# A change to a kernel

A Trainium2 kernel in raw Bass. Each change is traced through the code before it is run; then its result is given, and at the end why.

## The inputs

From the reference program:

~~~python
D_MODEL = 1024
BATCH = 1
SEQ = 512
DEPTH = 2
GRID_W = 64
CTX_LEN = 256
NORM_EPS = 1e-6
ROPE_BASE = 10000.0
N_MOD = 6
MLA_HEADS = 8
MLA_Q_LORA = 384
MLA_KV_LORA = 256
MLA_NOPE = 64
MLA_ROPE = 32
MLA_V = 64
MLA_WIDTH = MLA_HEADS * MLA_V
MLA_SCALE = (MLA_NOPE + MLA_ROPE) ** -0.5
ATTN_Q_BLOCK = 128
POOL_WINDOWS = (2, 4, 8, 16)
POOL_GROUPS = 4
POOL_GROUP_DIM = 128
POOL_WIDTH = POOL_GROUPS * POOL_GROUP_DIM
SWA_Q_HEADS = 8
SWA_KV_HEADS = 2
SWA_HEAD_DIM = 64
SWA_WINDOW = 128
SWA_BLOCK = 128
SWA_WIDTH = SWA_Q_HEADS * SWA_HEAD_DIM
SWA_SCALE = SWA_HEAD_DIM ** -0.5
N_BRANCHES = 3
IN_SPLITS = (MLA_Q_LORA, MLA_KV_LORA, MLA_ROPE, POOL_WIDTH, SWA_Q_HEADS * SWA_HEAD_DIM, SWA_KV_HEADS * SWA_HEAD_DIM, SWA_KV_HEADS * SWA_HEAD_DIM, N_BRANCHES * D_MODEL)
IN_OFFSETS = tuple(sum(IN_SPLITS[:j]) for j in range(len(IN_SPLITS) + 1))
IN_WIDTH = IN_OFFSETS[-1]
N_EXPERTS = 64
TOP_K = 8
N_GROUPS = 8
TOPK_GROUPS = 4
D_EXPERT = 256
D_SHARED = 256
~~~

The reference program's inputs, by name, type and shape:

~~~text
x: float32 [1, 512, 1024]
c: float32 [1, 1024]
ctx: float32 [1, 256, 1024]
c_ctx: float32 [1024]
w_mod: float32 [2, 1024, 6144]
b_mod: float32 [2, 6144]
g_mix: float32 [2, 1024]
g_ffn: float32 [2, 1024]
w_in: float32 [2, 1024, 5024]
g_mla_q: float32 [2, 384]
g_mla_kv: float32 [2, 256]
w_mla_uq: float32 [2, 384, 768]
w_mla_ukv: float32 [2, 256, 1024]
w_pool: float32 [2, 4, 128, 128]
pool_scale: float32 [2, 512]
swa_sink: float32 [2, 8]
w_br_mla: float32 [2, 512, 1024]
w_br_pool: float32 [2, 512, 1024]
w_br_swa: float32 [2, 512, 1024]
w_out: float32 [2, 1024, 1024]
w_router: float32 [2, 1024, 64]
router_bias: float32 [2, 64]
w_exp_gate: float32 [2, 64, 1024, 256]
w_exp_up: float32 [2, 64, 1024, 256]
w_exp_down: float32 [2, 64, 256, 1024]
w_sh_gate: float32 [2, 1024, 256]
w_sh_up: float32 [2, 1024, 256]
w_sh_down: float32 [2, 256, 1024]
g_final: float32 [1024]
~~~

## The kernel

This version passes the check below. Parts that the changes do not touch are left out, as marked.

~~~python
from contextlib import ExitStack
import concourse.bass as bass
from concourse import mybir
F32, F32R, BF16, I32 = mybir.dt.float32, mybir.dt.float32r, mybir.dt.bfloat16, mybir.dt.int32
ALU, ACT, AX = mybir.AluOpType, mybir.ActivationFunctionType, mybir.AxisListType
P = 128
D, DEPTH, SEQ, CTX = 1024, 2, 512, 256
DK = D // P
TOK = CTX + SEQ
NT, CT = TOK // P, CTX // P
EPS = 1e-6
QL, KVL, ROPE, POOLW, SWQ, SWKV = 384, 256, 32, 512, 512, 128
OFF_CQ, OFF_CKV, OFF_U, OFF_QS, OFF_KS, OFF_G = 0, 384, 672, 1184, 1696, 1952
HEADS, NOPE, VD, HD = 8, 64, 64, 64
MLA_SCALE, SWA_SCALE = (NOPE + ROPE) ** -0.5, HD ** -0.5
PIECES = 20
HALF = [2 + 2 * k for k in range(DK)]
GATE_PANELS = 3 * (D // 256)
E, DE, TOPK, GROUPS, KEEP = 64, 256, 8, 8, 4
ROUTED = 2.5
NEG = -1e30
UW = 800
UC, UL = 8, 8 + CTX + 16
MAXB = TOK // P
TABN = 120
UNROLL = 6
DEPTH_W = 3
CHUNK = 1024
LISTN = E * MAXB
HROW = D + E
RING, SLOT = 3, 4096
NVEC = 73
V_B, V_GM, V_GF, V_PS, V_GQ, V_GKV = 0, 48, 56, 64, 68, 71
CONSTS = {}
# ... lines 35 to 39 left out
NCONST = _at
MASK, MASK2 = 640, 512
def active(l):
    return list(range(NT)) if l < DEPTH - 1 else list(range(CT, NT))
def max_blocks(l):
    return (len(active(l)) * P * TOPK + E * (P - 1)) // P
def max_turns(l):
    return -(-max_blocks(l) // UNROLL) * UNROLL
class Job:
    def __init__(self, kind, args, drain, slot, fill, count):
        self.kind, self.args, self.drain, self.slot, self.fill, self.count = kind, args, drain, slot, fill, count
def make_plan():
# ... lines 52 to 68 left out
    def modulation(l, p, *between):
        add("modr", l, p, drain="act", panel=("mod", l, p))
        for kind, args, kw in between:
            add(kind, *args, **kw)
        add("mod", l, p, drain="dve")
    rest = [(0, p) for p in range(4, 12)] + [(l, p) for l in range(1, DEPTH) for p in range(12)]
    def more_modulation(*between):
        if rest:
            modulation(*rest.pop(0), *between)
        else:
            for kind, args, kw in between:
                add(kind, *args, **kw)
# ... lines 81 to 104 left out
    for l in range(DEPTH):
        A = active(l)
# ... lines 107 to 178 left out
def build(nc, x, c, ctx, c_ctx, w_mod, b_mod, g_mix, g_ffn, w_in, g_mla_q, g_mla_kv, w_mla_uq, w_mla_ukv, w_pool,
# ... lines 180 to 182 left out
    H = nc.dram_tensor("h_rows", [TOK, HROW], F32, kind="Internal").ap()
    Y8 = nc.dram_tensor("y_rows", [TOK * TOPK, D], F32, kind="Internal").ap()
    LISTS = [nc.dram_tensor(f"slot_list{l}", [P * LISTN, 1], I32, kind="Internal").ap() for l in range(DEPTH)]
    SPARE = [nc.dram_tensor(f"spare{s}", [P, 1], I32, kind="Internal").ap() for s in range(2)]
    XS = nc.dram_tensor("x_saved", [TOK, D], F32, kind="Internal").ap()
    jobs, names, panels = make_plan()
    panel_no = {p[0]: n for n, p in enumerate(panels)}
    with ExitStack() as stack:
        def sb(name, n, dt=F32, rows=P):
            return stack.enter_context(nc.sbuf_tensor(name, [rows, n], dt))
        def sem(name):
            return stack.enter_context(nc.semaphore(name))
        start = {}
        def region(name, n):
            t = sb(name, n)
            start[name] = nc.sbuf_base - 4 * n
            return t
        XA = region("region_x", 6144)
        HT = region("region_h", 6144)
        Q = region("region_q", 6144)
        K = region("region_k", 6144)
        VY = region("region_v", 6144)
        C = region("region_c", 4608)
# ... lines 206 to 208 left out
        def cst(name, rows=P):
            a, b = CONSTS[name]
            return con[0:rows, a:b]
# ... lines 212 to 217 left out
        AB = sb("AB", DEPTH * 32)
        ssq, rstd = sb("ssq", 8), sb("rstd", 8)
        scores = sb("scores", NT * E)
        key = sb("key", 3 * E)
        over = sb("over", E * (MAXB - 1))
        best = sb("best", 8)
# ... lines 224 to 237 left out
        def split_view(name, n):
            return nc.alloc_sbuf_tensor_at(f"{name}_split", [P, n], F32R, offset=start[name])[:]
# ... lines 240 to 246 left out
        def gate_weights(n):
            if n % 2 == 0:
                return [(0, Q_r[:, 3072:5120])]
            return [(0, Q_r[:, 5120:6144]), (4, C_r[:, 3072:4096])]
        XT = XA[:].rearrange("p (t d) -> p t d", t=NT)
# ... lines 252 to 257 left out
        def modrow(l, p):
            return VY[:, 4096:4608] if (l, p) < (0, 7) else C[:, 4096:4608]
        XN = Q[:].rearrange("p (t d) -> p t d", t=NT)
        sq = XA[:, 0:3840].rearrange("p (c n) -> p c n", c=5)
        qr = XA[:, 3840:5376].rearrange("p (c n) -> p c n", c=2)
        kr = XA[0:32, 5376:6144]
        rb = Q[:, 0:1536].rearrange("p (c n) -> p c n", c=2)
        QT = Q[:].rearrange("p (h n) -> p h n", h=HEADS)
        KT = K[:].rearrange("p (h n) -> p h n", h=HEADS)
        V = VY[:, 0:3072].rearrange("p (t n) -> p t n", t=NT)
        Ym = VY[:, 3072:6144].rearrange("p (c n) -> p c n", c=4)
        cs_m = VY[:, 3072:4096].rearrange("p (a n) -> p a n", a=2)
        cs_s = VY[:, 0:1024].rearrange("p (a n) -> p a n", a=2)
        Ys = VY[:, 0:3072].rearrange("p (c n) -> p c n", c=4)
        Yp = Q[:, 0:3072].rearrange("p (c n) -> p c n", c=4)
        Y = {"m": Ym, "s": Ys}
        Pb = C[:, 0:1536].rearrange("p (a n) -> p a n", a=2)
        PTb = C[:, 1536:3072].rearrange("p (a n) -> p a n", a=2)
        ytok = C[:, 3072:4096].rearrange("p (a n) -> p a n", a=2)
        QS = Q[:, 0:3072].rearrange("p (c n) -> p c n", c=4)
        KK = Q[:, 3072:4608].rearrange("p (c n) -> p c n", c=2)
        VS = Q[:, 4608:5376].rearrange("p (t n) -> p t n", t=NT)
        KS = Q[:, 5376:6144]
        U = K[:, 0:4 * UW].rearrange("p (c n) -> p c n", c=4)
        UT = K[:, 4 * UW:6 * UW].rearrange("p (c n) -> p c n", c=2)
        MG = K[:].rearrange("p (k n) -> p k n", k=DK)
        SG = C[:, 0:1536].rearrange("p (a n) -> p a n", a=2)
        mtmp = C[:, 1536:3072].rearrange("p (a n) -> p a n", a=2)
        BC = {("A2", 0): Q[:, 0:1024], ("A2", 1): Q[:, 1024:2048], ("B2", 0): Q[:, 2048:3072],
              ("B2", 1): Q[:, 3072:4096], ("gt1", 0): Q[:, 4096:5120], ("gt1", 1): Q[:, 5120:6144]}
        BC["gt2", 0], BC["gt2", 1] = BC["gt1", 0], BC["gt1", 1]
        fb = C[:, 0:2048].rearrange("p (a n) -> p a n", a=2)
        junk = C[:, 2048:3072]
        otmp = C[:, 3072:4096]
        Wt = rt[:, 4 * E:6 * E].rearrange("p (a n) -> p a n", a=2)
        tabf = rt[0:1, 0:2 * TABN + 8]
        xg = [C[:, 0:HROW], C[:, HROW:2 * HROW], HT[:, 0:HROW]]
        s1 = C[:, 2176:2688].rearrange("p (a n) -> p a n", a=2)
        hb = C[:, 2688:3200].rearrange("p (a n) -> p a n", a=2)
# ... lines 297 to 305 left out
        def gu(w):
            return w[:, 0:4096].rearrange("p (g k n) -> p g k n", g=2, k=DK)
# ... lines 308 to 310 left out
        PS = stack.enter_context(nc.psum_tensor("ps", [P, 4096], F32))
        slot = [PS[:, 1024 * i:1024 * i + 1024] for i in range(3)]
        OB = [PS[:, 3072:3584], PS[:, 3584:4096]]
        m_gu = [PS[:, 0:512], PS[:, 512:1024]]
        m_tr, m_y = PS[:, 1024:2048], PS[:, 2048:3072]
        m_h = PS[:, 3072:3328]
        s_con, s_vec, s_mask = sem("s_con"), sem("s_vec"), sem("s_mask")
        s_vecs = [sem(f"s_vecs{l}") for l in range(DEPTH)]
        s_panel = [sem(f"s_panel{i}") for i in range(RING)]
        filled = sem("filled")
        drained = {"act": sem("drained_act"), "dve": sem("drained_dve")}
        s_x, s_xs, s_xr = sem("s_x"), sem("s_xs"), sem("s_xr")
        s_csm, s_css = sem("s_csm"), sem("s_css")
        ssq_ready, var_ready, rstd_ready, xn_ready = sem("ssq_ready"), sem("var_ready"), sem("rstd_ready"), sem("xn_ready")
        pre_ssq, pre_var, pre_rstd = sem("pre_ssq"), sem("pre_var"), sem("pre_rstd")
        rms_rec, rms_sqrt, cn_ready = sem("rms_rec"), sem("rms_sqrt"), sem("cn_ready")
        roped, rope_copied = sem("roped"), sem("rope_copied")
        max_ready, exp_ready, o_full, o_drained = sem("max_ready"), sem("exp_ready"), sem("o_full"), sem("o_drained")
        sink_sum, sink_exp = sem("sink_sum"), sem("sink_exp")
        h_high, h_low, w_high, w_low = sem("h_high"), sem("h_low"), sem("w_high"), sem("w_low")
        y_high, y_low = sem("y_high"), sem("y_low")
        piece_high, piece_low = sem("piece_high"), sem("piece_low")
        kk_ready, u_zero, pooled = sem("kk_ready"), sem("u_zero"), sem("pooled")
        x_new, f_ready, s_h = sem("x_new"), sem("f_ready"), [sem("s_h0"), sem("s_h1")]
        w_ready, s_w = sem("w_ready"), [sem("s_w0"), sem("s_w1")]
        sh_silu = sem("sh_silu")
        setup_dve, tab_ready = sem("setup_dve"), sem("tab_ready")
        s_turns = sem("s_turns")
        cT_zero = sem("cT_zero")
        s_row, sink_neg = sem("s_row"), sem("sink_neg")
        s_half_a, s_half_b = ([sem(f"s_half_{h}{i}") for i in range(NT)] for h in "ab")
        b_summed, combined, s_out = sem("b_summed"), sem("combined"), sem("s_out")
        s_gfin, fin_ready = sem("s_gfin"), sem("fin_ready")
        loops_done, layer_done = sem("loops_done"), sem("layer_done")
        L = [{n: sem(f"{n}_{l}") for n in ("wgu0", "wgu1", "wgu2", "wdn0", "wdn1", "wdn2",
                                             "gu_done", "tr_done", "hT_done", "dn_done", "silu_done", "h_ready",
                                             "x_high", "x_low", "gu_high", "gu_low",
                                             "hT_ev", "y_a", "y_b", "gat0", "gat1", "gat2",
                                             "scat0", "scat1", "listed", "list_in", "slots_ready", "in_ready", "out_ready")}
             for l in range(DEPTH)]
        s_choice, s_empty, placed = sem("s_choice"), sem("s_empty"), sem("placed")
        chain = {e: [sem(f"chain_{e}"), 0] for e in ("act", "dve", "pool")}
        def step(e, eng, ins):
            chain[e][1] += 1
            ins.then_inc(chain[e][0], 1)
            eng.wait_ge(chain[e][0], chain[e][1])
        def after(eng, *name):
            j = names[name]
            eng.wait_ge(drained[j.drain], j.count)
        def full(l, kind):
            return l < DEPTH - 1 or kind in ("ckv", "kr", "ks")
        def pview(ps, everything, rows=P):
            return ps[0:rows, :].rearrange("p (b n) -> p b n", b=2)[:, :, 0:TOK // 2] if everything else ps[0:rows, 0:SEQ]
        def sview(buf, everything):
            return buf.rearrange("p (b n) -> p b n", b=2) if everything else buf[:, CTX:TOK]
        def attn(l, br, i):
            t, h = active(l)[i // HEADS], i % HEADS
            if br == "m":
                return t, h, 0, [(0, 0, 512), (512, 512, 256)] if t >= CT else [(0, 0, CTX)]
            if t < CT:
                return t, h, 512, [(512, 0, CTX)]
            a, b = max(CT, t - 1), min(NT - 1, t + 1)
            n = (b - a + 1) * P
            return t, h, 512 - n, [(512 - n, a * P, n), (512, 0, CTX)]
        def key_tiles(l, br, i):
            return [k // P + j for _, k, n in attn(l, br, i)[3] for j in range(n // P)]
        def exp_no(l, i):
            return (HEADS * NT if l else 0) + i + 1
        def tile_no(l, br, t):
            return (2 * NT if l else 0) + (len(active(l)) if br == "s" else 0) + active(l).index(t)
        def column(l, which, s, k):
            if which in ("A1", "A2"):
                at = l * 32 + (16 if which == "A2" else 0) + 2 * k + s
                return AB[:, at:at + 1]
            at = l * 96 + 2 * (8 * {"sh1": 0, "gt1": 2, "B2": 3, "gt2": 5}[which] + k) + s
            return modT[:, at:at + 1]
        def norm_no(l, i):
            return [0, NT, 1 + NT + len(active(1))][l] + i + 1
        def roped_no(l, what):
            return 8 * l + {"k": 1, 0: 2, 1: 3, "s": 4}[what]
        def max_no(l, i):
            return (HEADS * NT if l else 0) + i + 1
        def sink_no(l, t):
            return (NT if l else 0) + active(l).index(t) + 1
        def loaded(eng, key):
            n = panel_no[key]
            per = {"merge": 2, "shgu": 2, "uq": 6, "ukv": 4, "qs_high": 0}
            loads = sum(16 * per.get(panels[i][0][0], 1) for i in range(n % RING, n + 1, RING))
            eng.wait_ge(s_panel[n % RING], loads)
            return SLOT * (n % RING)
        def split_piece(l, i):
            if i < 4:
                key, at = ("ks", l), 512 * i
            else:
                key, at = (("qs", l), 512 * (i - 4)) if i < 12 else (("u", l), 512 * (i - 12))
            at += SLOT * (panel_no[key] % RING)
            if i < 4:
                high = ring_r[:, at + 2048:at + 2560]
# ... lines 409 to 411 left out
            else:
                k = i - 12
                high = C_r[:, 512 + 512 * k:1024 + 512 * k] if k < 4 else VY_r[:, 512 * k - 1024:512 * k - 512]
            return key, at, high
        def split_now(kind, a):
            if kind == "S" and a[1] == "m" and 18 <= a[2] < 30:
                return [a[2] - 18]
            if kind in ("qs", "qsp"):
                return {1: [12, 13, 14, 15], 2: [16, 17, 18, 19]}.get(a[1], [])
            return []
        def gate_panel(l, n2, b):
            return DK // 2 * b + n2
        def gate_key(l, i):
            return "merge", l, i % (DK // 2), i // (DK // 2)
        def gate_no(n2, b, cc):
            return DK * b + 2 * n2 + cc
        def gate_args(i):
            return i % DK // 2, i // DK, i % 2
        def store_no(l, n):
            return 16 * ((NT // 2 if l else 0) + n // 2 + 1)
        block = stack.enter_context(nc.Block())
        def loop_end(eng):
            eng.drain().then_inc(loops_done, 1)
        @block.sync
        def _(sp):
# ... lines 437 to 440 left out
            def load_vectors(l):
                at = 0
                for v in (b_mod, g_mix, g_ffn, pool_scale, g_mla_q, g_mla_kv):
                    rows = v.shape[1] // P
                    sp.dma_start(layer_vecs[l][at:at + rows, :], v[l].rearrange("(k p) -> k p", p=P)).then_inc(s_vecs[l], 16)
                    at += rows
                assert at == NVEC
# ... lines 448 to 450 left out
            def kpn(w, a, b):
                return w[:, a:b].rearrange("(k p) n -> p k n", p=P)
            def panel_parts(key):
                kind, l = key[0], key[1]
                if kind == "qs_high":
                    return []
                if kind == "mod":
                    return [(0, DK, kpn(w_mod[l], 512 * key[2], 512 * key[2] + 512))]
                if kind == "cq":
                    return [(0, DK, kpn(w_in[l], OFF_CQ, OFF_CKV))]
# ... lines 461 to 477 left out
                if kind == "merge":
                    n, b = key[2], key[3]
                    g0 = OFF_G + b * D + 256 * n
                    br = (w_br_mla, w_br_pool, w_br_swa)[b]
                    return [(0, DK, kpn(w_in[l], g0, g0 + 256)), (2048, 4, kpn(br[l], 256 * n, 256 * n + 256))]
                if kind == "wo":
                    return [(0, DK, kpn(w_out[l], 512 * key[2], 512 * key[2] + 512))]
                if kind == "router":
                    return [(0, DK, kpn(w_router[l], 0, E))]
# ... lines 487 to 489 left out
            def load_panel(n):
                key, _ = panels[n]
                if n >= RING:
                    sp.wait_ge(filled, panels[n - RING][1].fill)
                for at, ks, src in panel_parts(key):
                    w = src.shape[2]
                    dst = ring[:, SLOT * (n % RING) + at:SLOT * (n % RING) + at + ks * w]
                    sp.dma_start(dst.rearrange("p (k n) -> p k n", k=ks), src).then_inc(s_panel[n % RING], 16)
            done = [0]
            def load_until(key):
                while done[0] <= panel_no[key]:
                    load_panel(done[0])
                    done[0] += 1
# ... lines 503 to 509 left out
            for l in range(DEPTH):
                A = active(l)
# ... lines 512 to 528 left out
                def load_gate_up(e, s):
                    for g, w in enumerate((w_exp_gate, w_exp_up)):
                        sp.dma_start(WSL[s][:, 2048 * g:2048 * g + 2048],
                                     w[l][bass.ds(e, 1), :, :].rearrange("e (p k) n -> (e p) (k n)", p=P))\
                            .then_inc(sl[f"wgu{s}"], 16)
                def load_down(e, s):
                    sp.dma_start(wdn[s].rearrange("p c n -> p (c n)"),
                                 w_exp_down[l][bass.ds(e, 1), :, :].rearrange("e (p c) n -> (e p) (c n)", p=P))\
                        .then_inc(sl[f"wdn{s}"], 16)
                def expert(n):
                    return sp.value_load(tab[0:1, bass.ds(n, 1)], min_val=0, max_val=E - 1)
# ... lines 540 to 563 left out
                def save(i):
                    if l < DEPTH - 1 and A[i] >= CT:
                        sp.wait_ge(combined, i + 1)
                        sp.dma_start(XS[A[i] * P:A[i] * P + P, :], XT[:, A[i], :]).then_inc(s_xs, 16)
# ... lines 568 to 585 left out
        def _(pe):
            mm = nc.tensor.matmul
            def panel(key):
                at = loaded(pe, key)
                return ring[:, at:at + SLOT]
            def chunks(buf, k, w):
                return buf[:, 0:k * w].rearrange("p (k n) -> p k n", k=k)
            def project(ps, weight, src, everything, rows=P):
                pieces = [(0, 0, TOK // 2), (512, TOK // 2, TOK // 2)] if everything else [(0, CTX, SEQ)]
                for at, tok, n in pieces:
                    for k in range(len(weight)):
                        last = mm(ps[0:rows, at:at + n], weight[k], src[k][:, tok:tok + n],
                                  start=k == 0, stop=k == len(weight) - 1)
                return last
            def project3(o, stationary, moving):
                for k, ((wh, wl), (xh, xl)) in enumerate(zip(stationary, moving)):
                    mm(o, wh, xh, start=k == 0, stop=False)
                    mm(o, wh, xl, start=False, stop=False)
                    last = mm(o, wl, xh, start=False, stop=k == len(stationary) - 1)
                return last
            def rows2(tok, n):
                return [(h_hi[:, k, tok:tok + n], h_lo[:, k, tok:tok + n]) for k in range(DK)]
            def weights2(l, what, col, n):
                i0, per = {"ks": (0, 2), "qs": (4, 1), "u": (12, 1)}[what]
                pe.wait_ge(piece_low, PIECES * l + {"ks": 4, "qs": 12, "u": 20}[what])
                out_ = []
                for k in range(DK):
                    _, at, high = split_piece(l, i0 + k // per)
                    c = 256 * (k % 2) * (per - 1) + col
                    out_.append((high[:, c:c + n], ring_r[:, at + c:at + c + n]))
                return out_
            def turn(ps, tiles):
                for at, t in tiles:
                    last = nc.tensor.transpose(ps[0:t.shape[1], at:at + t.shape[0]], t, ident[0:t.shape[0], 0:t.shape[0]])
                return last
# ... lines 621 to 625 left out
                def turn_tokens(s, gathered):
                    pe.wait_ge(sl[f"gat{s}"], gathered)
                    v = xg[s][:, 0:D].rearrange("s (p k) -> s k p", k=DK)
                    turn(m_tr, [(k * P, v[:, k, :]) for k in range(DK)]).then_inc(sl["tr_done"], 1)
                def gate_up(s, w, n):
                    pe.wait_ge(sl["gu_low"], 4 * (n + 1))
                    pe.wait_ge(sl["x_low"], n + 1)
                    high, low = gu(w_hi[s]), gu(w_lo[w])
                    project3(m_gu[s], [(x_hi[:, s, k, :], x_lo[:, s, k, :]) for k in range(DK)],
                             [(high[:, :, k, :], low[:, :, k, :]) for k in range(DK)]).then_inc(sl["gu_done"], 1)
                def turn_hidden(s, n):
                    pe.wait_ge(sl["h_ready"], n + 1)
                    hv = hb[:, s, :].rearrange("s (p c) -> s c p", c=2)
                    turn(m_h, [(cc * P, hv[:, cc, :]) for cc in range(2)]).then_inc(sl["hT_done"], 1)
# ... lines 640 to 665 left out
            for job in jobs:
# ... lines 667 to 699 left out
                elif kind in ("cq", "ckv", "kr"):
                    l = a[0]
                    col, width, key = {"cq": (0, 384, "cq"), "ckv": (0, 288, "ckv"), "kr": (256, 288, "ckv")}[kind]
                    col += P * a[1] if len(a) > 1 else 0
                    w = chunks(panel((key, l)), DK, width)
                    rows = ROPE if kind == "kr" else P
                    after(pe, "h", l, DK - 2)
# ... lines 707 to 736 left out
                    w = panel(("ukv", l))
                    for k in range(2):
                        last = mm(ps[:, 0:512], ckvT[:, k, t * P:t * P + P], w[:, 1024 + 512 * k:1536 + 512 * k],
                                  start=k == 0, stop=k == 1)
                elif kind == "S":
                    l, br, i = a
                    t, h, _, parts = attn(l, br, i)
                    if i == 0:
                        if br == "m":
                            pe.wait_ge(rope_copied, 3 * (l + 1))
                            for j in range(4):
                                after(pe, "kn", l, j)
                            after(pe, "v", l, NT - 1)
                            after(pe, "v", l, NT - 2)
                            after(pe, "qn", l, 2)
                            after(pe, "qn", l, 3)
                        else:
                            pe.wait_ge(kk_ready, l + 1)
                            after(pe, "vs", l)
                    if br == "m":
                        q = QT[0:96, h, t * P:t * P + P]
                    else:
                        q = QS[64 * (h % 2):64 * (h % 2) + 64, h // 2, t * P:t * P + P]
                    for at, key, n in parts:
                        k = KT[0:96, h, key:key + n] if br == "m" else KK[64 * (h % 2):64 * (h % 2) + 64, h // 4, key:key + n]
                        last = mm(ps[:, at:at + n], q, k, start=True, stop=True)
                elif kind == "T":
                    l, br, i = a
                    if br == "m":
                        after(pe, "S", l, br, i)
                    else:
                        pe.wait_ge(exp_ready, exp_no(l, i))
                    n = len(key_tiles(l, br, i))
                    last = turn(ps, [(j * P, Pb[:, i % 2, j * P:j * P + P]) for j in range(n)])
                elif kind == "PV":
                    l, br, i = a
                    t, h = attn(l, br, i)[:2]
                    g = tiles_done[0]
                    after(pe, "T", l, br, i)
                    if h == 0 and g >= 2:
                        pe.wait_ge(o_drained, g - 1)
                    ks = key_tiles(l, br, i)
                    for j, kt in enumerate(ks):
# ... lines 780 to 790 left out
                elif kind in ("qsp", "ksp"):
                    l = a[0]
                    after(pe, kind[:2], *a)
                    src = QS[:, a[1], :] if kind == "qsp" else KS
                    last = mm(ps[:, 0:SEQ], cst("perm16"), src[:, CTX:TOK], start=True, stop=True)
                elif kind == "vs":
# ... lines 797 to 799 left out
                elif kind in ("u", "pm"):
# ... lines 801 to 806 left out
                    else:
                        pe.wait_ge(pooled, 4 * l + j + 1)
                        w = chunks(panel(("pm", l)), 4, P)[:, j, :]
                        for col, n in streams:
# ... lines 811 to 847 left out
                elif kind == "o":
                    l, t = a
                    for half in range(2):
                        w = chunks(panel(("wo", l, half)), DK, 512)
                        if t == active(l)[0]:
                            after(pe, "b", l, 3, 2, 1)
                        for k in range(DK):
                            last = mm(ps[:, 512 * half:512 * half + 512], MG[:, k, t * P:t * P + P], w[:, k, :],
                                      start=k == 0, stop=k == DK - 1)
                elif kind == "f":
# ... lines 858 to 877 left out
                elif kind == "sd":
# ... lines 879 to 881 left out
                    after(pe, "sT", l, t)
                    for half in range(2):
                        for cc in range(2):
                            last = mm(ps[:, 512 * half:512 * half + 512], hTb[:, n % 2, cc * P:cc * P + P],
                                      w[:, cc, 512 * half:512 * half + 512], start=cc == 0, stop=cc == 1)
                elif kind == "pos":
                    l, t = a
                    A = active(l)
# ... lines 890 to 892 left out
                elif kind == "cnt":
                    A = active(a[0])
# ... lines 895 to 904 left out
                elif kind == "moe":
# ... lines 906 to 910 left out
                    for i in range(len(active(l))):
                        pe.wait_ge(s_half_b[i], 16 * (l + 1))
                        if i >= 2:
                            pe.wait_ge(combined, NT * l + i - 1)
                        for half in range(2):
                            for j in range(TOPK // 2):
                                at = D * j + 512 * half
# ... lines 918 to 923 left out
        def _(act):
            A_ = nc.scalar.activation
            def copy(o, i):
                return A_(o, i, ACT.Copy)
            def copy_scaled(o, i, factor):
                return A_(o, i, ACT.Copy, scale=factor)
            def moe(l):
# ... lines 931 to 933 left out
                def tokens(s, count):
                    act.wait_ge(sl["tr_done"], count)
                    copy(x_hi[:, s, :, :], m_tr.rearrange("p (k s) -> p k s", k=DK)).then_inc(sl["x_high"], 1)
                def silu(s, count):
                    act.wait_ge(sl["gu_done"], count)
                    A_(s1[:, s, :], m_gu[s][:, 0:DE], ACT.Silu).then_inc(sl["silu_done"], 1)
                def split_high(s, w, turns):
                    act.wait_ge(sl[f"wgu{w}"], 32 * turns)
                    for c in range(0, 4096, CHUNK):
                        copy(w_hi[s][:, c:c + CHUNK], WSL[w][:, c:c + CHUNK]).then_inc(sl["gu_high"], 1)
                act.sem_inc(sl["y_a"], 1)
                act.wait_ge(filled, names["sd", l, active(l)[-1]].fill)
# ... lines 946 to 952 left out
                with act.Fori(0, max_turns(l) // UNROLL) as m:
                    with act.If(UNROLL * m < n_blocks):
                        for r in range(UNROLL):
# ... lines 956 to 960 left out
                            with act.If(n <= n_blocks):
                                act.wait_ge(sl["dn_done"], n)
                                act.wait_ge(sl[f"scat{1 - s}"], 16 * (UNROLL // 2 * m + r // 2 + 1))
                                copy(yb[:, 1 - s, 0:512], m_y[:, 0:512]).then_inc(sl["y_a"], 1)
                            with act.If(n + 2 < n_blocks):
                                split_high(s, r % 3, 2 * m + r // 3 + 2)
            def weights_high(l, i):
                at = loaded(act, gate_key(l, i))
                if i == 0:
                    act.wait_ge(filled, names["yT", l, "s", NT - 1].fill)
                for k0, piece in gate_weights(i):
                    ins = copy(piece, ring[:, at + 256 * k0:at + 256 * k0 + piece.shape[1]])
                if gate_key(l, i)[3]:
                    ins = copy(ring_r[:, at + 3072:at + 4096], ring[:, at + 2048:at + 3072])
                ins.then_inc(w_high, 1)
            for job in jobs:
# ... lines 977 to 994 left out
                elif kind == "modr":
                    last = copy(modrow(*a), ps[:, 0:512])
                elif kind == "h" and mine:
                    k = a[1]
# ... lines 999 to 1003 left out
                elif kind in ("cq", "ckv"):
# ... lines 1005 to 1007 left out
                    if l and kind == "ckv" and a[1] == 0:
                        act.wait_ge(s_xs, 16 * (NT - CT))
                    copy(sview(dst, ev), pview(ps, ev))
                    last = A_(sview(sq[:, i, :], ev), pview(ps, ev), ACT.Square)
                elif kind == "kr":
                    last = copy(sview(kr, True), pview(ps, True, 32))
                elif kind in ("rq", "rk"):
                    i = int(kind == "rk")
# ... lines 1016 to 1018 left out
                elif kind == "krp":
                    act.wait_ge(roped, roped_no(l, "k"))
                    for h in range(HEADS):
                        ins = copy(KT[64:96, h, :], kr)
                    ins.then_inc(rope_copied, 1)
                elif kind == "qr":
                    ev = full(l, kind)
                    last = A_(sview(qr[:, a[1], :], ev), pview(ps, ev), ACT.Copy, scale=-MLA_SCALE)
                elif kind == "qrp":
                    j = a[1]
                    act.wait_ge(roped, roped_no(l, j))
                    for h in range(4 * j, 4 * j + 4):
                        ins = copy(sview(QT[64:96, h, :], full(l, kind)),
                                   sview(qr[32 * (h % 4):32 * (h % 4) + 32, j, :], full(l, kind)))
                    ins.then_inc(rope_copied, 1)
                elif kind in ("qn", "kn") and mine:
                    T_, ev = (QT, full(l, kind)) if kind == "qn" else (KT, True)
                    for hh in range(2):
                        last = A_(sview(T_[0:64, 2 * a[1] + hh, :], ev), pview(ps[64 * hh:64 * hh + 64, :], ev, 64), ACT.Copy,
                                  scale=-MLA_SCALE if kind == "qn" else 1.0)
                elif kind == "v" and mine:
                    last = copy(V[:, a[1], :], ps[:, 0:512])
                elif kind == "S":
                    _, br, i = a
# ... lines 1043 to 1053 left out
                        A_(Pb[:, i % 2, 0:w], Pb[:, i % 2, 0:w], ACT.Exp, scale=-1.0, bias=nb[:, 8 * (g % 2) + h:8 * (g % 2) + h + 1],
                           accum_out=den[:, 8 * (g % 2) + h:8 * (g % 2) + h + 1]).then_inc(exp_ready, 1)
                        if h == HEADS - 1:
                            act.wait_ge(sink_sum, sink_no(l, t))
                            A_(nb[:, 16 + 8 * (g % 2):24 + 8 * (g % 2)], nb[:, 16 + 8 * (g % 2):24 + 8 * (g % 2)], ACT.Exp)\
                                .then_inc(sink_exp, 1)
                elif kind == "T" and mine:
                    n = P * len(key_tiles(l, a[1], a[2]))
                    last = copy(PTb[:, a[2] % 2, 0:n], ps[:, 0:n])
                elif kind == "yT":
                    t = a[2]
                    last = copy(Y[a[1]][:, :, t * P:t * P + P], ps[:, 0:512].rearrange("p (c n) -> p c n", c=4))
                elif kind == "qs":
                    last = A_(sview(QS[:, a[1], :], full(l, kind)), pview(ps, full(l, kind)), ACT.Copy, scale=-SWA_SCALE)
                elif kind == "ks":
                    last = copy(sview(KS, True), pview(ps, True))
                elif kind == "ksp":
                    act.wait_ge(roped, roped_no(l, "s"))
                    for kv in range(2):
                        for half in range(2):
                            ins = copy(KK[64 * half:64 * half + 64, kv, :], KS[64 * kv:64 * kv + 64, :])
                    ins.then_inc(kk_ready, 1)
                elif kind == "vs":
                    last = copy(VS, ps[:, 0:TOK].rearrange("p (t n) -> p t n", t=NT))
                elif kind == "u":
                    if a[1] == 0:
                        act.wait_ge(u_zero, l + 1)
                    last = copy(U[:, a[1], UL:UL + SEQ], ps[:, 0:SEQ])
                    if l < DEPTH - 1:
                        last = copy(U[:, a[1], UC:UC + CTX], ps[:, 512:512 + CTX])
                elif kind == "g":
                    i = gate_no(*a[1:])
                    if i >= 2:
                        after(act, "b", l, *gate_args(i - 2))
                    ev = full(l, kind)
                    A_(sview(SG[:, i % 2, :], ev), pview(ps, ev), ACT.Sigmoid).then_inc(drained["act"], 1)
                    if a[1] == a[3] == 0 and a[2]:
                        t0 = 0 if full(l, kind) else CTX
                        for k in range(4):
                            copy(y_hi[a[2]][:, k, t0:TOK], (Ym, Yp, Ys)[a[2]][:, k, t0:TOK]).then_inc(y_high, 1)
                    i = gate_panel(*a[:3])
                    if a[3] == 0 and i + 1 < GATE_PANELS:
                        weights_high(l, i + 1)
                elif kind == "bc":
                    if a[1] == "gt2":
                        after(act, "o", l, active(l)[-1])
                    last = copy(BC[a[1], a[2]], ps)
                elif kind == "o":
                    n = active(l).index(a[1])
# ... lines 1103 to 1106 left out
                elif kind == "f":
                    last = copy(hT[:, :, a[1] * P:a[1] * P + P], ps.rearrange("p (k n) -> p k n", k=DK))
                elif kind == "r":
                    last = A_(scores[:, a[1] * E:a[1] * E + E], ps[:, 0:E], ACT.Sigmoid)
# ... lines 1111 to 1114 left out
                elif kind == "sT":
                    n = active(l).index(a[1])
                    last = copy(hTb[:, n % 2, :], ps[:, 0:DE])
                elif kind == "moe":
                    moe(l)
                    loop_end(act)
                    if l < DEPTH - 1:
                        def normed(t):
                            act.wait_ge(pre_rstd, NT * l + t + 1)
                            copy_scaled(XN[:, t, :], XT[:, t, :], rstd[:, t:t + 1]).then_inc(xn_ready, 1)
# ... lines 1125 to 1142 left out
                if kind == "S" and a[1] == "m" and a[2] in HALF:
                    k = HALF.index(a[2])
                    copy(h_hi[:, k, :], hT[:, k, :]).then_inc(h_high, 1)
                for i in split_now(kind, a) if kind != "qsp" else ():
                    key, at, high = split_piece(l, i)
                    loaded(act, key)
                    if i == 4:
                        act.wait_ge(filled, panels[panel_no["qs_high", l] - RING][1].fill)
                    elif i == 12:
                        act.wait_ge(filled, names["yT", l, "m", NT - 1].fill)
                    copy(high, ring[:, at:at + 512]).then_inc(piece_high, 1)
        @block.vector
        def _(dve):
            vec = nc.vector
            tt, ts, stt = vec.tensor_tensor, vec.tensor_scalar, vec.scalar_tensor_tensor
            def link(ins):
                step("dve", dve, ins)
            def rotate(rows, ps, tables, br, n_rows=P):
                lat, tmp = rows[:, CTX:TOK], tmp_rope[br][0:n_rows, 0:SEQ]
                tt(tmp, ps[0:n_rows, 0:SEQ], tables[0:n_rows, 1, :], ALU.mult)
                ins = tt(lat, lat, tables[0:n_rows, 0, :], ALU.mult)
                link(ins)
                return tt(lat, lat, tmp, ALU.add)
            def weights_low(l, i):
                at = SLOT * (panel_no[gate_key(l, i)] % RING)
                dve.wait_ge(w_high, GATE_PANELS * l + i + 1)
                for k0, piece in gate_weights(i):
                    a, b = at + 256 * k0, at + 256 * k0 + piece.shape[1]
                    ins = tt(ring_r[:, a:b], ring[:, a:b], piece, ALU.subtract)
                if gate_key(l, i)[3]:
                    a, b, c = at + 2048, at + 3072, at + 4096
                    ins = tt(ring_r[:, a:b], ring[:, a:b], ring_r[:, b:c], ALU.subtract)
                ins.then_inc(w_low, 1)
            def inv_mean(out_, in_, n):
                link(ts(out_, in_, 1.0 / n, EPS, ALU.mult, ALU.add))
                return vec.reciprocal(out_, out_)
# ... lines 1179 to 1214 left out
            def place_tokens(l, t, ps):
                M, (base, u, b) = Mb[:, t * E:t * E + E], (key[:, i * E:i * E + E] for i in range(3))
                n = active(l).index(t)
                a, _ = CONSTS["thr"]
# ... lines 1219 to 1231 left out
                def tokens(s, n):
                    dve.wait_ge(sl["x_high"], n + 1)
                    tt(x_lo[:, s, :, :], m_tr.rearrange("p (k s) -> p k s", k=DK), x_hi[:, s, :, :], ALU.subtract)\
                        .then_inc(sl["x_low"], 1)
                def split_low(s, w, n, pieces):
                    for c in pieces:
                        a = slice(CHUNK * c, CHUNK * c + CHUNK)
                        dve.wait_ge(sl["gu_high"], 4 * n + c + 1)
                        tt(w_lo[w][:, a], WSL[w][:, a], w_hi[s][:, a], ALU.subtract).then_inc(sl["gu_low"], 1)
                def hidden(s, w, n):
                    e = dve.value_load(tab[0:1, bass.ds(n, 1)], min_val=0, max_val=E - 1)
                    dve.wait_ge(sl["silu_done"], n + 1)
                    stt(hb[:, s, :], s1[:, s, :], xg[w][:, bass.ds(e + D, 1)], m_gu[s][:, DE:2 * DE],
                        ALU.mult, ALU.mult).then_inc(sl["h_ready"], 1)
                def turned_hidden(s, n):
                    dve.wait_ge(sl["hT_done"], n + 1)
                    vec.tensor_copy(hTb[:, s, :], m_h).then_inc(sl["hT_ev"], 1)
# ... lines 1249 to 1276 left out
            def combine(l):
                A = active(l)
                def finish(i):
                    t = A[i]
                    if l < DEPTH - 1:
                        dve.wait_ge(pre_ssq, NT * l + i + 1)
                        inv_mean(ssq[:, t:t + 1], ssq[:, t:t + 1], D).then_inc(pre_var, 1)
                        return
                    dve.wait_ge(ssq_ready, norm_no(l + 1, i))
                    inv_mean(ssq[:, t:t + 1], ssq[:, t:t + 1], D).then_inc(var_ready, 1)
                    dve.wait_ge(s_gfin, 16)
                    dve.wait_ge(rstd_ready, norm_no(l + 1, i))
                    stt(XT[:, t, :], XT[:, t, :], rstd[:, t:t + 1], BC["A2", 0], ALU.mult, ALU.mult)\
                        .then_inc(fin_ready, 1)
# ... lines 1291 to 1306 left out
            for job in jobs:
# ... lines 1308 to 1377 left out
                elif kind in ("qsp", "ksp"):
                    if kind == "ksp":
                        dve.wait_ge(s_css, 16 * (l + 1))
                    rotate(QS[:, a[1], :] if kind == "qsp" else KS, ps, cs_s, "s").then_inc(roped, 1)
                    dve.wait_ge(roped, 8 * l + (5 + a[1] if kind == "qsp" else 4))
                elif kind in ("qn", "kn") and mine:
# ... lines 1384 to 1527 left out
        @block.gpsimd
        def _(pool):
            gp = nc.gpsimd
            turns = s_turns
            def link(ins):
                step("pool", pool, ins)
            for l in range(DEPTH):
                pool.dma_start(bias[:, l * E:l * E + E], router_bias[l].partition_broadcast(P)).then_inc(s_row, 16)
                pool.dma_start(sink[:, 2 * l * HEADS:(2 * l + 1) * HEADS], swa_sink[l].partition_broadcast(P)).then_inc(s_row, 16)
            pool.wait_ge(s_con, 16)
            pool.wait_ge(s_row, 32 * DEPTH)
            for l in range(DEPTH):
                ins = gp.tensor_scalar(sink[:, (2 * l + 1) * HEADS:(2 * l + 2) * HEADS],
                                       sink[:, 2 * l * HEADS:(2 * l + 1) * HEADS], -1.0, None, ALU.mult)
            ins.then_inc(sink_neg, 1)
            for l in range(DEPTH):
                A, sl = active(l), L[l]
                pool.wait_ge(filled, names["yT", l, "m", NT - 1].fill)
                gp.memset(K[:, 0:4 * UW], 0.0).then_inc(u_zero, 1)
                pool.wait_ge(u_zero, l + 1)
                lo, hi = (0, UW) if l < DEPTH - 1 else (UL - 8, UW)
                for g in range(4):
                    after(pool, "u", l, g)
                    u, bufs = U[:, g, :], [UT[:, 0, :], UT[:, 1, :]]
                    link(gp.tensor_tensor(bufs[0][:, lo + 1:hi], u[:, lo:hi - 1], u[:, lo + 1:hi], ALU.add))
                    src, a, b = 0, lo + 1, hi
                    for d in (1, 2, 4)[:g]:
                        a, b = a + d, b - d
                        link(gp.tensor_tensor(bufs[1 - src][:, a:b], bufs[src][:, a - d:b - d], bufs[src][:, a + d:b + d], ALU.add))
                        src = 1 - src
                    w = bufs[src]
                    link(gp.tensor_scalar(w[:, a:b], w[:, a:b], 1.0 / (2 << g), None, ALU.mult))
                    e0 = CONSTS["edges"][0] + 16 * g
                    edge = con[:, e0:e0 + 16].rearrange("p (a n) -> p a n", a=2)
                    for start, n in ((UL, SEQ), (UC, CTX))[:2 if l < DEPTH - 1 else 1]:
                        for side in range(2):
                            v = w[:, start + side * (n - 8):start + side * (n - 8) + 8]
                            ins = gp.tensor_tensor(v, v, edge[:, side, :], ALU.mult)
                        link(ins)
                    for start, n in ((UL, SEQ), (UC, CTX))[:2 if l < DEPTH - 1 else 1]:
                        ins = gp.tensor_tensor(u[:, start:start + n], w[:, start:start + n], u[:, start:start + n], ALU.subtract)
                    ins.then_inc(pooled, 1)
                    pool.wait_ge(pooled, 4 * l + g + 1)
                for n, t in enumerate(A):
                    pool.wait_ge(f_ready, n + 1 + (NT if l else 0))
# ... lines 1573 to 1588 left out
                def column(n):
                    return pool.value_load(tab[0:1, bass.ds(n + TABN, 1)], min_val=0, max_val=LISTN - 1)
                def gather(w, n, free=None):
                    at = column(n)
                    if free is not None:
                        pool.wait_ge(sl["h_ready"], free)
                    gp.tensor_copy(idx_in[:, w:w + 1], rows[:, bass.ds(at, 1)]).then_inc(sl["in_ready"], 1)
                    pool.wait_ge(sl["in_ready"], n + 1)
                    pool.sem_inc(turns, 1)
                    pool.indirect_dma_start(xg[w], None, H, bass.IndirectOffsetOnAxis(ap=idx_in[:, w:w + 1], axis=0),
                                            bounds_check=TOK - 1, oob_is_err=False).then_inc(sl[f"gat{w}"], 16)
                def add_block(s, k, before):
                    at = column(k)
                    pool.wait_ge(sl[f"scat{s}"], 16 * (before + 1))
                    gp.tensor_copy(idx_out[:, s:s + 1], slots[:, bass.ds(at, 1)]).then_inc(sl["out_ready"], 1)
                    pool.wait_ge(sl["out_ready"], k + 1)
                    pool.wait_ge(sl["y_a"], k + 2)
                    pool.wait_ge(sl["y_b"], k + 2)
                    pool.sem_inc(turns, 1)
                    pool.indirect_dma_start(Y8, bass.IndirectOffsetOnAxis(ap=idx_out[:, s:s + 1], axis=0), yb[:, s, :], None,
                                            bounds_check=TOK * TOPK - 1, oob_is_err=False).then_inc(sl[f"scat{s}"], 16)
# ... lines 1610 to 1635 left out
    def put(name, v):
        a, b = CONSTS[name]
        con[:, a:b] = v
# ... lines 1639 to 1662 left out
    def rope(dim):
        n = dim // 4
        t = np.arange(SEQ)
        inv = np.float32(10000.0) ** (-np.arange(n, dtype=np.float32) / np.float32(n))
        table = np.zeros((P, 2, SEQ), np.float32)
        for p in range(P):
            part, f = p % dim // n, p % n
            pos = (t // 64 if part < 2 else t % 64).astype(np.float32)
            ang = pos * inv[f]
            table[p, 0] = np.cos(ang)
            table[p, 1] = np.sin(ang) * (-1 if part % 2 == 0 else 1)
        return table
    return {"consts": con, "mask": mask.astype(np.float32), "rope_mla": rope(ROPE), "rope_swa": rope(HD),
            "choice": choice, "nobody": nobody}
_INS = ['x', 'c', 'ctx', 'c_ctx', 'w_mod', 'b_mod', 'g_mix', 'g_ffn', 'w_in', 'g_mla_q', 'g_mla_kv', 'w_mla_uq',
        'w_mla_ukv', 'w_pool', 'pool_scale', 'swa_sink', 'w_br_mla', 'w_br_pool', 'w_br_swa', 'w_out', 'w_router',
        'router_bias', 'w_exp_gate', 'w_exp_up', 'w_exp_down', 'w_sh_gate', 'w_sh_up', 'w_sh_down', 'g_final']
def kernel(**inputs):
# ... lines 1681 to 1685 left out
    for name, a in [(n, inputs[n]) for n in _INS] + list(constants().items()):
        a = np.ascontiguousarray(a)
        arrays[f"in_{name}"] = a
        args.append(nc.dram_tensor(f"in_{name}", a.shape, mybir.dt.from_np(a.dtype), kind="ExternalInput").ap())
    args.append(nc.dram_tensor("out_0", (1, SEQ, D), F32, kind="ExternalOutput").ap())
# ... lines 1691 to 1694 left out
~~~

## The check

Each version is built for the chip and then run in the instruction-level simulator with its race detector on. The run must end, and the outputs must be finite and agree with the reference within bounds. A version can fail by a data race, a semaphore race, a deadlock, NaN or inf, wrong values, a read of memory that it has not written, or a refusal by the build. The simulator fills memory that was never written with NaN and refuses most reads of bytes that still belong to an earlier tile.

## Change 1, to the kernel above

~~~diff
--- before.py
+++ after.py
@@ -275,7 +275,7 @@
         PTb = C[:, 1536:3072].rearrange("p (a n) -> p a n", a=2)
         ytok = C[:, 3072:4096].rearrange("p (a n) -> p a n", a=2)
         QS = Q[:, 0:3072].rearrange("p (c n) -> p c n", c=4)
-        KK = Q[:, 3072:4608].rearrange("p (c n) -> p c n", c=2)
+        KK = [[Q[:, 3072:3840], K[:, 4800:5568]], [Q[:, 3840:4608], Q[:, 5376:6144]]]
         VS = Q[:, 4608:5376].rearrange("p (t n) -> p t n", t=NT)
         KS = Q[:, 5376:6144]
         U = K[:, 0:4 * UW].rearrange("p (c n) -> p c n", c=4)
@@ -330,7 +330,7 @@
         h_high, h_low, w_high, w_low = sem("h_high"), sem("h_low"), sem("w_high"), sem("w_low")
         y_high, y_low = sem("y_high"), sem("y_low")
         piece_high, piece_low = sem("piece_high"), sem("piece_low")
-        kk_ready, u_zero, pooled = sem("kk_ready"), sem("u_zero"), sem("pooled")
+        kk_ready, kk_zero, u_zero, pooled = sem("kk_ready"), sem("kk_zero"), sem("u_zero"), sem("pooled")
         x_new, f_ready, s_h = sem("x_new"), sem("f_ready"), [sem("s_h0"), sem("s_h1")]
         w_ready, s_w = sem("w_ready"), [sem("s_w0"), sem("s_w1")]
         sh_silu = sem("sh_silu")
@@ -752,13 +752,14 @@
                             after(pe, "qn", l, 3)
                         else:
                             pe.wait_ge(kk_ready, l + 1)
+                            pe.wait_ge(kk_zero, l + 1)
                             after(pe, "vs", l)
                     if br == "m":
                         q = QT[0:96, h, t * P:t * P + P]
                     else:
-                        q = QS[64 * (h % 2):64 * (h % 2) + 64, h // 2, t * P:t * P + P]
+                        q = QS[:, h // 2, t * P:t * P + P]
                     for at, key, n in parts:
-                        k = KT[0:96, h, key:key + n] if br == "m" else KK[64 * (h % 2):64 * (h % 2) + 64, h // 4, key:key + n]
+                        k = KT[0:96, h, key:key + n] if br == "m" else KK[h // 4][h % 2][:, key:key + n]
                         last = mm(ps[:, at:at + n], q, k, start=True, stop=True)
                 elif kind == "T":
                     l, br, i = a
@@ -1069,10 +1070,10 @@
                     last = copy(sview(KS, True), pview(ps, True))
                 elif kind == "ksp":
                     act.wait_ge(roped, roped_no(l, "s"))
-                    for kv in range(2):
-                        for half in range(2):
-                            ins = copy(KK[64 * half:64 * half + 64, kv, :], KS[64 * kv:64 * kv + 64, :])
-                    ins.then_inc(kk_ready, 1)
+                    act.wait_ge(u_zero, l + 1)
+                    copy(KK[0][0][0:64, :], KS[0:64, :])
+                    copy(KK[0][1][64:128, :], KS[0:64, :])
+                    copy(KK[1][0][0:64, :], KS[64:128, :]).then_inc(kk_ready, 1)
                 elif kind == "vs":
                     last = copy(VS, ps[:, 0:TOK].rearrange("p (t n) -> p t n", t=NT))
                 elif kind == "u":
@@ -1543,8 +1544,13 @@
             for l in range(DEPTH):
                 A, sl = active(l), L[l]
                 pool.wait_ge(filled, names["yT", l, "m", NT - 1].fill)
+                gp.memset(Q[:, 3072:4608], 0.0)
+                gp.memset(KK[0][1], 0.0)
                 gp.memset(K[:, 0:4 * UW], 0.0).then_inc(u_zero, 1)
                 pool.wait_ge(u_zero, l + 1)
+                pool.wait_ge(kk_ready, l + 1)
+                gp.memset(KK[1][1][0:64, :], 0.0).then_inc(kk_zero, 1)
+                pool.wait_ge(kk_zero, l + 1)
                 lo, hi = (0, UW) if l < DEPTH - 1 else (UL - 8, UW)
                 for g in range(4):
                     after(pool, "u", l, g)
~~~

### Trace

1. The hunks in order.
 - `KK` becomes four views of 768 columns. `KK[0][0]` is Q 3072:3840, `KK[0][1]` is K 4800:5568, `KK[1][0]` is Q 3840:4608, and `KK[1][1]` is Q 5376:6144, the same bytes as `KS`.
 - A semaphore `kk_zero` is added.
 - PE at the first "s" score waits for `kk_zero`. Its `q` grows from 64 to 128 rows, and `k` becomes `KK[h // 4][h % 2]` over 128 rows.
 - ACT at "ksp" gains a wait on `u_zero` and makes three copies instead of four.
 - Pool gains two memsets before the `u_zero` memset. After it come a wait on `kk_ready`, a memset of `KK[1][1][0:64, :]` and a self-wait.

2. Arithmetic of the scores. Chunk `h // 2` of `QS` holds head h in rows 0:64 when h is even and in rows 64:128 when h is odd. The other 64 rows now hold another head, so the matching key rows must be zero.
 - h=0 uses `KK[0][0]`. Rows 0:64 come from `copy(KK[0][0][0:64, :], KS[0:64, :])`; rows 64:128 come from `gp.memset(Q[:, 3072:4608], 0.0)`.
 - h=3 uses `KK[0][1]`. Rows 64:128 are KS rows 0:64; rows 0:64 come from `gp.memset(KK[0][1], 0.0)`.
 - h=4 uses `KK[1][0]`. Rows 0:64 are KS rows 64:128; rows 64:128 come from the Q memset.
 - h=7 uses `KK[1][1]`. Rows 64:128 are KS rows 64:128 in place, which is kv 1; rows 0:64 are zeroed last.
 All four agree with the old `KK[64 * (h % 2):..., h // 4]`, and every row has a writer.

3. Is the extra half of `q` written and finite? `qs` copies all 128 rows of a chunk and `rotate` updates all 128 rows of the latent columns. Even and odd heads of one chunk were already read in adjacent jobs. In layer 1 `full(l, "qs")` is false, so only columns 256:768 are written, and `active(1)` starts at `CT`=2, so `t * P` is at least 256. Zero times a finite number is zero, so no NaN enters.

4. Legality. The matmul has 128 contraction rows, 128 output rows and at most 512 columns per part; `attn` gives n of at most 384 and 256. The output pieces are unchanged, so no bank changes. Stationary and moving operands both start at partition 0. ACT copies from rows 0:64 to 64:128 and back; the old loop made the same two moves, and dim 0 still steps one row. GpSimd memsets touch SBUF only. No SBUF is added. One semaphore comes on top of roughly 58 in `L` and fewer than 100 others.

5. Do the early memsets overwrite something live? Pool first passes `pool.wait_ge(filled, names["yT", l, "m", NT - 1].fill)`. PE issues in order and the skill has matmuls complete in order, so every "m" score that read `QT` (Q 3072:4608 is heads 4 and 5) or `KT` (K 4800:5568 is parts of heads 6 and 7) is finished. The ACT and DVE writers of those bytes preceded the scores. `VS` at 4608:5376, `KS` at 5376:6144 and `QS` at 0:3072 lie outside the early memsets, so an ACT copy of "ks" or "qs" running beside them is safe.

6. Is K 4800:5568 free during the window branch? `U` is K 0:3200 and `UT` ends at 6 * 800 = 4800, so pooling stops exactly at the new block. `MG` covers all of K, with 4800:5568 in k=6 and 7, and is written by "b" jobs. The gate weights that feed them begin with `act.wait_ge(filled, names["yT", l, "s", NT - 1].fill)`, after the last window score. The definition of `tmp_rope` is left out, so a hidden overlap there cannot be ruled out or claimed. `split_piece` places its visible high parts in ring, C and VY.

7. Gate weights in Q 3072:6144 also begin only behind that same `yT` wait, so they cannot hit `KK[1][1]` or the Q blocks while the scores read them.

8. Does `act.wait_ge(u_zero, l + 1)` cover all three memsets, when only the third increments? The skill warns that consecutive Pool instructions are no barrier between Q7 cores. Each core, however, takes its own 16 partitions of every instruction in order, and the instruction completes when all eight cores have their writes drained. The third memset complete on all cores therefore means the first two are complete on each. `u_zero` rises once per layer, giving 1 and then 2, matching `l + 1`.

9. The late memset destroys KS rows 0:64. Their readers are ACT copies one and two; the third copy carries `kk_ready`, and ACT is strict FIFO. Pool waits `kk_ready` at `l + 1` first. The PE read of `KS` for the permutation precedes the DVE rotation, which signals `roped`, which ACT awaited before copying. That chain orders the earlier readers and writers too. The memset leaves rows 64:128 alone. PE then waits both `kk_ready` and `kk_zero`, so it sees the copies and the zeros.

10. Can the new waits close a cycle? Pool needs `kk_ready`, ACT needs `u_zero`, and `u_zero` is issued before Pool waits on `kk_ready`, so that pair is open. Next, Pool now reaches pooling only after "ksp". If "pm" came before "ksp" in the plan, PE would wait on `pooled` for ever. But "pm" results land in `Yp`, Q 0:3072, the bytes of `QS`, so "pm" must follow the window scores, and those follow "ksp". The "u" jobs on ACT need only `u_zero`.

11. A second possible cycle: ACT at "ksp" now depends on the last "m" `yT` on PE. If "ksp" stood before an ACT job feeding that `yT`, there would be a hang. The exact order is left out. `KS` overlays `QT` head 7 and `cs_s`, which the rotation reads, overlays `V`, so "ksp" must follow the last "m" score and value product. ACT already waits on the same `yT` fill in the split at i == 12, in the "qs" job with index 1. Only a narrow gap between the last value product and `yT` could hold "ksp"; no printed line places it there.

12. Next layer: Pool's memsets for l=1 again wait the l=1 `yT` fill, long after layer 0's scores. `kk_ready` and `kk_zero` each rise once per layer, so thresholds 1 and 2 are met by one increment each.

13. Weighing. The riskiest access is the memset over `KS` rows 0:64, closed by `pool.wait_ge(kk_ready, l + 1)` on one side and `pe.wait_ge(kk_zero, l + 1)` on the other. What remains is hidden: the plan's place for "ksp" and the place of `tmp_rope`. The forecast is a pass.

Verdict before the run: it passes the check (chance of passing: 83 in 100).

### Result

The version passed the check. It also gave the right result on a Trainium2 chip.

## Why change 1 passed

A near version failed with a data race:

~~~text
RaceCondition: Serialization hazard (Pool instruction with Q7 core 0 writing SBUF partitions 64-79 then Pool instruction with Q7 core 4 writing SBUF partitions 64-79): the earlier instruction is Pool instruction #13 and engine Pool is only synchronized with Pool instructions through #11 when the current instruction issues; two Q7 cores both reading, or both writing, the same 16 SBUF partitions at the same time can corrupt data and hang the Pool engine (seen on trn2 hardware). Make the Pool engine wait for the earlier instruction's completion before it issues the current one.
Earlier instruction:
[cut]
~~~

From that version to this one:

~~~diff
--- before.py
+++ after.py
@@ -1545,6 +1545,5 @@
                 A, sl = active(l), L[l]
                 pool.wait_ge(filled, names["yT", l, "m", NT - 1].fill)
-                gp.memset(KK[0][0][64:128, :], 0.0)
-                gp.memset(KK[1][0][64:128, :], 0.0)
+                gp.memset(Q[:, 3072:4608], 0.0)
                 gp.memset(KK[0][1], 0.0)
                 gp.memset(K[:, 0:4 * UW], 0.0).then_inc(u_zero, 1)
@@ -1552,4 +1551,5 @@
                 pool.wait_ge(kk_ready, l + 1)
                 gp.memset(KK[1][1][0:64, :], 0.0).then_inc(kk_zero, 1)
+                pool.wait_ge(kk_zero, l + 1)
                 lo, hi = (0, UW) if l < DEPTH - 1 else (UL - 8, UW)
                 for g in range(4):
~~~

The easiest place to break was the run of Pool memsets with no wait between them. `gp.memset(Q[:, 3072:4608], 0.0)`, `gp.memset(KK[0][1], 0.0)` and the memset of `K[:, 0:4 * UW]` all cover 128 rows from partition 0, so each Q7 core keeps the same 16 partitions in all three.

The near version zeroed only the needed halves with `gp.memset(KK[0][0][64:128, :], 0.0)` and `gp.memset(KK[1][0][64:128, :], 0.0)`. Cores are counted from an operand's start partition, so there core 0 writes 64-79. The 128-row memset after them gives 64-79 to core 4. The message names exactly that pair of cores. Its instruction #13 is likely the second half memset, and the current one likely `gp.memset(KK[0][1], 0.0)`. The deciding rule comes from the message; the Trainium skill adds that consecutive Pool instructions are no barrier between cores.

The wider memset also clears rows 0:64, which is harmless: ACT copies the keys in only after `act.wait_ge(u_zero, l + 1)`. The added `pool.wait_ge(kk_zero, l + 1)` follows a memset that also starts at partition 0; the message does not show it to be needed, and the version without it alone is not run.

The trace in hindsight. The forecast was right. Step 8 decided the Pool order, but on a rule stated too widely.

Step 8: "takes its own 16 partitions of every instruction" is false in general: cores are counted from the operand's start partition, so a memset of 64:128 puts core 0 on 64-79. Its conclusion still holds, since each core takes its share of every instruction in order; that all three early memsets start at partition 0 is a fact the step never checked.

Steps 2, 5, 6 and 9 recount correctly. Steps 10 and 11 inferred the place of "pm" and "ksp" from overlays because `make_plan` is partly left out; step 6 left `tmp_rope` open. The simulator pass settles these doubts for the checked run: no deadlock and no reported overlap. The chip run gave the right result.

To carry over. When adding Pool memsets over partition slices, compare start partitions of neighbouring Pool instructions that touch the same partitions: if they differ, different Q7 cores can meet on 16 partitions unless Pool waits for the earlier completion.
